# A change to a kernel

A Trainium2 kernel in Tile. Each change is traced through the code before it is run; then its result is given, and at the end why.

## The inputs

From the reference program:

~~~python
D_MODEL = 2048
BATCH = 1
SEQ = 512
DEPTH = 1
N_MIXERS = 3
PLE_DIM = 256
D_FF = 4 * D_MODEL
CHUNK = 64
EPS = 1e-6
GLA_HEADS = 4
GLA_DK = D_MODEL // 2 // GLA_HEADS
GLA_DV = D_MODEL // GLA_HEADS
GLA_GATE_RANK = 16
GLA_GATE_NORM = 16.0
HGRN_EXPAND = 128
HGRN_HEADS = D_MODEL // HGRN_EXPAND
HGRN_DK = HGRN_EXPAND
HGRN_DV = D_MODEL // HGRN_HEADS
SSM_EXPAND = 2
SSM_DINNER = SSM_EXPAND * D_MODEL
SSM_HEADDIM = 64
SSM_HEADS = SSM_DINNER // SSM_HEADDIM
SSM_GROUPS = 8
SSM_STATE = 128
SSM_CONV = 4
SSM_CONV_DIM = SSM_DINNER + 2 * SSM_GROUPS * SSM_STATE
N_GLA = len(range(0, DEPTH, N_MIXERS))
N_HGRN = len(range(1, DEPTH, N_MIXERS))
N_SSM = len(range(2, DEPTH, N_MIXERS))
kernel_name = 'hybrid_gla_hgrn2_mamba2_trunk'
~~~

The reference program's inputs, by name, type and shape:

~~~text
x: float32 [1, 512, 2048]
p: float32 [1, 1, 512, 256]
norm_mix: float32 [1, 2048]
norm_mlp: float32 [1, 2048]
norm_ple: float32 [1, 2048]
norm_final: float32 [2048]
w_up: float32 [1, 2048, 8192]
w_down: float32 [1, 8192, 2048]
w_ple_proj: float32 [1, 256, 2048]
w_ple_gate: float32 [1, 2048, 2048]
gla_w_in: float32 [1, 2048, 6160]
gla_w_gk2: float32 [1, 16, 1024]
gla_b_gk: float32 [1, 1024]
gla_gn: float32 [1, 512]
gla_w_out: float32 [1, 2048, 2048]
hgrn_lb_logits: float32 [1, 2048]
hgrn_w_in: float32 [0, 2048, 8192]
hgrn_gn: float32 [0, 128]
hgrn_w_out: float32 [0, 2048, 2048]
ssm_w_in: float32 [0, 2048, 10304]
ssm_conv_w: float32 [0, 4, 6144]
ssm_conv_b: float32 [0, 6144]
ssm_dt_bias: float32 [0, 64]
ssm_a_log: float32 [0, 64]
ssm_d: float32 [0, 64]
ssm_norm: float32 [0, 4096]
ssm_w_out: float32 [0, 4096, 2048]
~~~

## The kernel

This version passes the check below.

~~~python
from contextlib import ExitStack
import numpy as np
import concourse.bass as bass
import concourse.tile as tile
from concourse import mybir
from concourse._compat import with_exitstack
F32 = mybir.dt.float32
F32R = mybir.dt.float32r
U8 = mybir.dt.uint8
I32 = mybir.dt.int32
AF = mybir.ActivationFunctionType
ALU = mybir.AluOpType
P = 128
T = 512
D = 2048
DFF = 8192
NK = D // P
NTT = T // P
H = 4
DK = 256
DV = 512
RANK = 16
PLE = 256
EPS = 1e-6
HALVES = (64, 32, 16, 8, 4, 2, 1)
FFC = 1024
NFK = FFC // P
_INS = [
    "x", "p", "norm_mix", "norm_mlp", "norm_ple", "norm_final", "w_up", "w_down",
    "w_ple_proj", "w_ple_gate", "gla_w_in", "gla_w_gk2", "gla_b_gk", "gla_gn", "gla_w_out",
]
def shape_constants():
    ident = np.eye(P, dtype=np.float32)
    restart = np.ones((P, T), np.float32)
    restart[:, ::P] = 0.0
    s = np.arange(P)[:, None]
    c = np.arange(64)[None, :]
    masks = []
    for h in HALVES:
        lo = 2 * h * (c // h)
        m = ((s >= lo) & (s < lo + h)).astype(np.float32)
        masks.append(np.tile(m, (1, NTT)))
    masks.append(np.tile(np.eye(P, dtype=np.float32), (1, NTT)))
    return ident, restart, np.ascontiguousarray(np.concatenate(masks, axis=1))
@with_exitstack
def trunk_kernel(ctx, tc, a, out):
    nc = tc.nc
    const = ctx.enter_context(tc.tile_pool(name="const", bufs=1))
    wpool = ctx.enter_context(tc.tile_pool(name="wpool", bufs=4))
    spool = ctx.enter_context(tc.tile_pool(name="spool", bufs=34))
    small = ctx.enter_context(tc.tile_pool(name="small", bufs=8))
    mm = ctx.enter_context(tc.tile_pool(name="mm", bufs=6, space=bass.MemoryType.PSUM))
    at = ctx.enter_context(tc.tile_pool(name="at", bufs=2, space=bass.MemoryType.PSUM))
    dram = ctx.enter_context(tc.tile_pool(name="dram", bufs=1, space=bass.MemoryType.DRAM))
    def slot(shape, name, dtype=F32):
        return spool.tile(shape, dtype, tag="s", name=name)
    def tiny(shape, name):
        return small.tile(shape, F32, tag="tiny", name=name)
    def bank(name):
        return mm.tile([P, 512], F32, tag="mm", name=name)
    def abank(name):
        return at.tile([P, 512], F32, tag="at", name=name)
    ident = const.tile([P, P], F32, name="ident")
    nc.sync.dma_start(ident, a["c_ident"])
    ones = const.tile([P, P], F32, name="ones")
    nc.vector.memset(ones, 1.0)
    VOFF = {}
    vcols = const.tile([P, 64], F32, name="vcols")
    off = 0
    for n in ("norm_mix", "norm_mlp", "norm_ple", "gla_b_gk", "gla_gn"):
        VOFF[n] = off
        off += a[n].shape[1] // P
    vrows = [const.tile([n, P], F32, name=f"vrows{b}") for b, n in enumerate((16, off - 16))]
    for n in VOFF:
        k = a[n].shape[1] // P
        eng, dst = (nc.scalar, vrows[0]) if n == "norm_mix" else (nc.gpsimd, vrows[1][VOFF[n] - 16:VOFF[n] - 16 + k, :])
        eng.dma_start(dst, a[n].rearrange("o (k p) -> (o k) p", p=P))
    def vec_columns(b):
        n, o = ((16, 0), (off - 16, 16))[b]
        ps = bank(f"ps_vec{b}")
        nc.tensor.transpose(out=ps[:, :n], in_=vrows[b], identity=ident[:n, :n])
        nc.vector.tensor_copy(vcols[:, o:o + n], ps[:, :n])
    def vec(n, k):
        return vcols[:, VOFF[n] + k:VOFF[n] + k + 1]
    restart = const.tile([P, T], F32, name="restart")
    masks = const.tile([P, 256 * len(HALVES) + T], U8, name="masks")
    att_diag = const.tile([P, T], F32, name="att_diag")
    xT_d = dram.tile([NK, P, T], F32, name="xT_d")
    gated_d = dram.tile([NK, P, T], F32, name="gated_d")
    def load_w(src, shape, name):
        raw = wpool.tile(shape, F32, tag="raw", name=f"raw_{name}", bufs=3)
        nc.sync.dma_start(raw, src)
        hi = wpool.tile(shape, F32R, tag="whi", name=f"whi_{name}")
        nc.scalar.copy(hi, raw)
        lo = wpool.tile(shape, F32R, tag="wlo", name=f"wlo_{name}")
        nc.vector.tensor_tensor(out=lo, in0=raw, in1=hi.bitcast(F32), op=ALU.subtract)
        return hi, lo
    def w_rows(w, k0, nk, c0, nc_):
        return w[k0 * P:(k0 + nk) * P, c0:c0 + nc_].rearrange("(k p) c -> p k c", p=P)
    def mm3(ps, wa, wb, first, last):
        nc.tensor.matmul(ps, lhsT=wa[0], rhs=wb[0], start=first, stop=False)
        nc.tensor.matmul(ps, lhsT=wa[0], rhs=wb[1], start=False, stop=False)
        nc.tensor.matmul(ps, lhsT=wa[1], rhs=wb[0], start=False, stop=last)
    def hl(t):
        return t[:, 0, :], t[:, 1, :]
    def step(bg):
        if bg is not None:
            next(bg, None)
    def proj_a(w, k0, xs, c0, ncols, evac, bg=None, name="pa"):
        n = len(xs)
        for g in range(ncols // 256):
            pss = [bank(f"ps_{name}{g}_{i}") for i in range(2)]
            for k4 in range(n // 4):
                hi, lo = load_w(w_rows(w, k0 + 4 * k4, 4, c0 + 256 * g, 256), [P, 4, 256], f"{name}{g}_{k4}")
                for kk in range(4):
                    k = 4 * k4 + kk
                    for i in range(2):
                        s = slice(i * P, (i + 1) * P)
                        mm3(pss[i], (hi[:, kk, s], lo[:, kk, s]), hl(xs[k]), k == 0, k == n - 1)
                step(bg)
            for i in range(2):
                evac(2 * g + i, pss[i])
    def proj_b(w, xs, c0, evac, bg=None, name="pb"):
        n = len(xs)
        pss = [bank(f"ps_{name}_{t}") for t in range(NTT)]
        for k2 in range(n // 2):
            hi, lo = load_w(w_rows(w, 2 * k2, 2, c0, 512), [P, 2, 512], f"{name}_{k2}")
            for kk in range(2):
                k = 2 * k2 + kk
                for t in range(NTT):
                    s = slice(t * P, (t + 1) * P)
                    xh, xl = hl(xs[k])
                    mm3(pss[t], (xh[:, s], xl[:, s]), (hi[:, kk, :], lo[:, kk, :]), k == 0, k == n - 1)
            step(bg)
        for t in range(NTT):
            evac(t, pss[t])
    def rstd_of(ssum, n, w, name):
        ms = tiny([P, w], f"ms_{name}")
        nc.vector.tensor_scalar(out=ms, in0=ssum, scalar1=1.0 / n, scalar2=EPS, op0=ALU.mult, op1=ALU.add)
        hb = small.tile([P, w], I32, tag="tiny", name=f"hb_{name}")
        nc.vector.tensor_single_scalar(hb, ms.bitcast(I32), 1, op=ALU.arith_shift_right)
        y = tiny([P, w], f"y0_{name}")
        nc.vector.tensor_scalar(
            out=y.bitcast(I32), in0=hb, scalar1=-1.0, scalar2=float(0x5F3759DF), op0=ALU.mult, op1=ALU.add)
        for i in range(3):
            u = tiny([P, w], f"u{i}_{name}")
            nc.vector.tensor_tensor(out=u, in0=y, in1=y, op=ALU.mult)
            nc.vector.scalar_tensor_tensor(out=u, in0=ms, scalar=-0.5, in1=u, op0=ALU.mult, op1=ALU.mult)
            y2 = tiny([P, w], f"y{i + 1}_{name}")
            nc.vector.scalar_tensor_tensor(out=y2, in0=u, scalar=1.5, in1=y, op0=ALU.add, op1=ALU.mult)
            y = y2
        return y
    def token_sums(sq, name):
        ps = abank(f"ps_ts_{name}")
        for t in range(NTT):
            nc.tensor.matmul(ps[:, t:t + 1], lhsT=sq[:, t * P:(t + 1) * P], rhs=ones[:, :1], start=True, stop=True)
        return ps[:, :NTT]
    def bcast(r, dst, name):
        dg = slot([P, NTT, P], f"dg_{name}")
        nc.vector.tensor_tensor(
            out=dg, in0=ident.unsqueeze(1).broadcast_to([P, NTT, P]),
            in1=r.unsqueeze(2).broadcast_to([P, NTT, P]), op=ALU.mult)
        ps = abank(f"ps_bc_{name}")
        nc.tensor.matmul(ps, lhsT=ones, rhs=dg.rearrange("p a b -> p (a b)"), start=True, stop=True)
        nc.scalar.copy(dst, ps)
    x2 = a["x"].rearrange("o t d -> (o t) d")
    w_in = a["gla_w_in"].rearrange("o k c -> (o k) c")
    rb = const.tile([P, T], F32, name="rb")
    rtok = const.tile([P, NTT], F32, name="rtok")
    ssq = const.tile([P, 8, NTT], F32, name="ssq")
    X = [None] * NK
    def load(shape, name):
        return wpool.tile(shape, F32, tag="ld", name=name, bufs=3)
    xc = [None] * (NK // 2)
    def x_load(cc):
        xc[cc] = load([P, NTT, 256], f"x_{cc}")
        nc.sync.dma_start(xc[cc], x2[:, cc * 256:(cc + 1) * 256].rearrange("(j p) c -> p j c", p=P))
    def x_tile(k):
        ps = abank(f"ps_xT{k}")
        for j in range(NTT):
            nc.tensor.transpose(
                out=ps[:, j * P:(j + 1) * P], in_=xc[k // 2][:, j, (k % 2) * P:(k % 2 + 1) * P], identity=ident)
        if k == 0:
            vec_columns(0)
        xt = slot([P, 2, T], f"X_{k}", F32R)
        nc.scalar.activation(out=xt[:, 0, :], in_=ps, func=AF.Copy, scale=vec("norm_mix", k))
        nc.vector.scalar_tensor_tensor(
            out=xt[:, 1, :], in0=ps, scalar=vec("norm_mix", k), in1=xt[:, 0, :].bitcast(F32),
            op0=ALU.mult, op1=ALU.subtract)
        X[k] = xt
        raw = slot([P, T], f"xr_{k}")
        nc.vector.tensor_copy(raw, ps)
        nc.gpsimd.dma_start(xT_d[k], raw)
    def x_squares(cc):
        junk = slot([P, NTT, 256], f"xsq_{cc}")
        for j in range(NTT):
            nc.scalar.activation(
                out=junk[:, j, :], in_=xc[cc][:, j, :], func=AF.Square, accum_out=ssq[:, cc, j:j + 1])
    q = [None] * H
    k_ = [None] * H
    v = [None] * H
    og = [None] * H
    c_ = [None] * H
    def evac_q(h):
        q[h] = slot([P, 2, T], f"q_{h}")
        def f(i, ps):
            nc.vector.scalar_tensor_tensor(
                out=q[h][:, i, :], in0=ps, scalar=DK ** -0.5, in1=rb, op0=ALU.mult, op1=ALU.mult)
        return f
    def evac_k(h):
        k_[h] = slot([P, 2, T], f"k_{h}")
        def f(i, ps):
            nc.vector.tensor_tensor(out=k_[h][:, i, :], in0=ps, in1=rb, op=ALU.mult)
        return f
    ps_lr = bank("ps_lr")
    pss = [bank(f"ps_qk0_{i}") for i in range(4)]
    wqk = [None] * (NK // 4)
    def qk_weights(k4):
        wqk[k4] = [
            load_w(w_rows(w_in, 4 * k4, 4, 1024 * b, 256), [P, 4, 256], f"qk0_{b}_{k4}") for b in range(2)]
    def low_rank(k):
        wt = ws[k // 8][:, k % 8, :]
        if k:
            nc.tensor.matmul(ps_lr[:96, :], lhsT=wt[:, :96], rhs=X[k][:, 1, :], start=False, stop=False)
        nc.tensor.matmul(ps_lr, lhsT=wt, rhs=X[k][:, 0, :], start=k == 0, stop=k == NK - 1)
        if not k:
            nc.tensor.matmul(ps_lr[:96, :], lhsT=wt[:, :96], rhs=X[k][:, 1, :], start=False, stop=False)
    x_load(0)
    x_tile(0)
    qk_weights(0)
    x_tile(1)
    x_load(1)
    x_squares(0)
    ready = 2
    for k in range(NK):
        if k % 4 == 2 and k < NK - 2:
            qk_weights(k // 4 + 1)
        for i in range(4):
            hi, lo = wqk[k // 4][i // 2]
            s = slice((i % 2) * P, (i % 2 + 1) * P)
            mm3(pss[i], (hi[:, k % 4, s], lo[:, k % 4, s]), hl(X[k]), k == 0, k == NK - 1)
        if k == 0:
            vec_columns(1)
            lr_raw = slot([P, NK, RANK], "lr_raw")
            nc.gpsimd.dma_start(lr_raw, w_in[:, 6144:6160].rearrange("(k p) c -> p k c", p=P))
            ws = []
            for b in range(2):
                t = slot([P, NK // 2, P], f"lr_w{b}", F32R)
                nc.vector.memset(t.bitcast(F32), 0.0)
                nc.vector.tensor_copy(t, t.bitcast(F32))
                src = lr_raw[:, b * 8:(b + 1) * 8, :]
                for o in (0, 32, 64):
                    nc.scalar.copy(t[:, :, o:o + RANK], src)
                nc.vector.tensor_tensor(out=t[:, :, 96:96 + RANK], in0=src, in1=t[:, :, 0:RANK].bitcast(F32), op=ALU.subtract)
                ws.append(t)
        if k > 1:
            low_rank(k - 2)
        for _ in range(2):
            if ready < NK:
                if ready % 2 == 0 and ready // 2 + 1 < NK // 2:
                    x_load(ready // 2 + 1)
                x_tile(ready)
                if ready % 2:
                    x_squares(ready // 2)
                ready += 1
        if k == 2:
            w2_raw = slot([P, 1024], "w2_raw")
            nc.gpsimd.memset(w2_raw, 0.0)
            for b in (0, 32, 64, 96):
                nc.gpsimd.dma_start(w2_raw[b:b + RANK, :], a["gla_w_gk2"].rearrange("o r c -> (o r) c"))
            W2 = slot([P, 1024], "W2", F32R)
            nc.scalar.copy(W2, w2_raw)
            nc.vector.tensor_tensor(out=W2[64:96, :], in0=w2_raw[64:96, :], in1=W2[64:96, :].bitcast(F32), op=ALU.subtract)
            nc.gpsimd.dma_start(restart, a["c_restart"])
            nc.gpsimd.memset(att_diag, 0.0)
            nm = a["c_masks"].shape[1]
            for o in range(0, nm, 1024):
                w = min(1024, nm - o)
                mf = slot([P, w], f"mask_f{o}")
                nc.gpsimd.dma_start(mf, a["c_masks"][:, o:o + w])
                nc.gpsimd.tensor_copy(masks[:, o:o + w], mf)
        if k == NK - 4:
            ssum = tiny([P, NTT], "ssum_x")
            nc.vector.tensor_reduce(out=ssum, in_=ssq.rearrange("p c j -> p j c"), axis=mybir.AxisListType.X, op=ALU.add)
            r = rstd_of(ssum, D, NTT, "x")
            nc.vector.tensor_copy(rtok, r)
            bcast(rtok, rb, "x")
    low_rank(NK - 2)
    low_rank(NK - 1)
    fq, fk = evac_q(0), evac_k(0)
    lrs = slot([P, T], "lrs")
    nc.vector.tensor_tensor(out=lrs, in0=ps_lr, in1=rb, op=ALU.mult)
    L = slot([P, T], "L", F32R)
    nc.scalar.copy(L, lrs)
    nc.vector.tensor_tensor(out=L[32:64, :], in0=lrs[32:64, :], in1=L[32:64, :].bitcast(F32), op=ALU.subtract)
    for i in range(2):
        fq(i, pss[i])
    for i in range(2):
        fk(i, pss[2 + i])
    def decay(h):
        yield
        av = slot([P, 2, T], f"za_{h}")
        mn = slot([P, 2, T], f"zm_{h}")
        for d in range(2):
            f = 2 * h + d
            ps = bank(f"ps_z{h}_{d}")
            nc.tensor.matmul(ps, lhsT=W2[:, f * P:(f + 1) * P], rhs=L, start=True, stop=True)
            nc.scalar.activation(out=av[:, d, :], in_=ps, func=AF.Abs, bias=vec("gla_b_gk", f))
            nc.vector.tensor_scalar(
                out=mn[:, d, :], in0=ps, scalar1=vec("gla_b_gk", f), scalar2=0.0, op0=ALU.add, op1=ALU.min)
        yield
        nc.scalar.activation(out=av, in_=av, func=AF.Exp, scale=-1.0)
        nc.scalar.activation(out=av, in_=av, func=AF.Ln, bias=1.0)
        nc.vector.tensor_tensor(out=mn, in0=mn, in1=av, op=ALU.subtract)
        yield
        c_[h] = slot([P, 2, T], f"c_{h}")
        for d in range(2):
            nc.vector.tensor_tensor_scan(
                out=c_[h][:, d, :], data0=restart, data1=mn[:, d, :], initial=0.0, op0=ALU.mult, op1=ALU.add)
        yield
    def pair(t, hh):
        return t.rearrange("p d (b two h) -> p (d b) two h", two=2, h=hh)
    AH = [None] * 3
    yield_ = None
    def scores(h):
        c, qq, kk = c_[h], q[h], k_[h]
        psl = [None] * 4
        made = []
        def make(i):
            hh = HALVES[i]
            nb = 2 * T // (2 * hh)
            e = slot([P, 2, T], f"e_{h}_{i}")
            cv, ev = pair(c, hh), pair(e, hh)
            ref = cv[:, :, 0, hh - 1:hh].broadcast_to([P, nb, hh])
            nc.vector.tensor_tensor(out=ev[:, :, 0, :], in0=ref, in1=cv[:, :, 0, :], op=ALU.subtract)
            nc.vector.tensor_tensor(out=ev[:, :, 1, :], in0=cv[:, :, 1, :], in1=ref, op=ALU.subtract)
            nc.scalar.activation(out=e, in_=e, func=AF.Exp, scale=1.0 / 16)
            qt = slot([P, 2, T // 2], f"qt_{h}_{i}")
            nc.vector.tensor_tensor(
                out=qt.rearrange("p d (b h) -> p (d b) h", h=hh), in0=pair(qq, hh)[:, :, 1, :], in1=ev[:, :, 1, :],
                op=ALU.mult)
            nc.vector.tensor_tensor(out=e, in0=kk, in1=e, op=ALU.mult)
            return qt, e
        def use(i, qt, kt):
            if i % 2 == 0:
                psl[i // 2] = abank(f"ps_l_{h}_{i}")
            o = (i % 2) * 256
            for j in range(NTT):
                for d in range(2):
                    nc.tensor.matmul(
                        psl[i // 2][:, o + j * 64:o + (j + 1) * 64], lhsT=kt[:, d, j * P:(j + 1) * P],
                        rhs=qt[:, d, j * 64:(j + 1) * 64], start=d == 0, stop=d == 1)
        def put(i):
            hh = HALVES[i]
            o = (i % 2) * 256
            nc.vector.copy_predicated(
                out=att_diag.rearrange("p (b two h) -> p b two h", two=2, h=hh)[:, :, 1, :],
                mask=masks[:, i * 256:(i + 1) * 256].rearrange("p (b h) -> p b h", h=hh),
                data=psl[i // 2][:, o:o + 256].rearrange("p (b h) -> p b h", h=hh))
        n = len(HALVES)
        for i in range(n):
            made.append(make(i))
            yield
            if i:
                use(i - 1, *made[i - 1])
            if i % 2 == 0 and i:
                yield
                put(i - 2)
                put(i - 1)
        pr = slot([P, 2, T], f"pr_{h}")
        nc.vector.tensor_tensor(out=pr, in0=qq, in1=kk, op=ALU.mult)
        yield
        use(n - 1, *made[n - 1])
        for j in range(NTT):
            for d in range(2):
                nc.tensor.matmul(
                    psl[3][:, 256 + j:257 + j], lhsT=pr[:, d, j * P:(j + 1) * P], rhs=ones[:, :1],
                    start=d == 0, stop=d == 1)
        eq = slot([P, 2, T], f"eq_{h}")
        nc.scalar.activation(out=eq, in_=c, func=AF.Exp, scale=1.0 / 16)
        ek = slot([P, 2, T], f"ek_{h}")
        c3 = c.rearrange("p d (j t) -> p (d j) t", t=P)
        nc.vector.tensor_tensor(
            out=ek.rearrange("p d (j t) -> p (d j) t", t=P), in0=c3[:, :, P - 1:P].broadcast_to([P, 8, P]), in1=c3,
            op=ALU.subtract)
        nc.scalar.activation(out=ek, in_=ek, func=AF.Exp, scale=1.0 / 16)
        etot = tiny([P, 2, NTT], f"etot_{h}")
        nc.vector.tensor_copy(etot, eq.rearrange("p d (j t) -> p d j t", t=P)[:, :, :, P - 1])
        yield
        put(n - 1)
        nc.vector.copy_predicated(
            out=att_diag.rearrange("p (j t) -> p j t", t=P),
            mask=masks[:, 256 * n:256 * n + T].rearrange("p (j t) -> p j t", t=P),
            data=psl[3][:, 256:260].unsqueeze(2).broadcast_to([P, NTT, P]))
        nc.vector.tensor_tensor(out=eq, in0=qq, in1=eq, op=ALU.mult)
        nc.vector.tensor_tensor(out=ek, in0=kk, in1=ek, op=ALU.mult)
        yield
        pa, pb = abank(f"ps_off0_{h}"), abank(f"ps_off1_{h}")
        def off(dst, sj, t0, nt):
            for d in range(2):
                nc.tensor.matmul(
                    dst, lhsT=ek[:, d, sj * P:(sj + 1) * P], rhs=eq[:, d, t0 * P:(t0 + nt) * P],
                    start=d == 0, stop=d == 1)
        off(pa[:, 0:128], 0, 1, 1)
        off(pa[:, 384:512], 2, 3, 1)
        for d in range(2):
            nc.vector.tensor_scalar_mul(eq[:, d, 3 * P:], eq[:, d, 3 * P:], etot[:, d, 2:3])
            nc.vector.tensor_scalar_mul(ek[:, d, :P], ek[:, d, :P], etot[:, d, 1:2])
        yield
        off(pa[:, 128:384], 0, 2, 2)
        off(pb[:, 0:256], 1, 2, 2)
        yield
        parts = (
            (0, ((att_diag[:, 0:128], 0), (pa[:, 0:384], 128))),
            (1, ((att_diag[:, 128:256], 0), (pb[:, 0:256], 128))),
            (2, ((att_diag[:, 256:384], 0), (pa[:, 384:512], 128))),
        )
        for j, srcs in parts:
            AH[j] = slot([P, 2, T - j * P], f"AH_{h}_{j}", F32R)
            for s, o in srcs:
                w = s.shape[1]
                nc.scalar.copy(AH[j][:, 0, o:o + w], s)
                nc.vector.tensor_tensor(
                    out=AH[j][:, 1, o:o + w], in0=s, in1=AH[j][:, 0, o:o + w].bitcast(F32), op=ALU.subtract)
        yield
    G = [None] * H
    def evac_v(h):
        v[h] = [None] * NTT
        def f(t, ps):
            r = rtok[:, t:t + 1]
            if t == NTT - 1:
                vt = slot([P, DV], f"v_{h}_{t}")
                nc.scalar.activation(out=vt, in_=ps, func=AF.Copy, scale=r)
            else:
                vt = slot([P, 2, DV], f"v_{h}_{t}", F32R)
                nc.scalar.activation(out=vt[:, 0, :], in_=ps, func=AF.Copy, scale=r)
                nc.vector.scalar_tensor_tensor(
                    out=vt[:, 1, :], in0=ps, scalar=r, in1=vt[:, 0, :].bitcast(F32), op0=ALU.mult, op1=ALU.subtract)
            v[h][t] = vt
        return f
    def evac_og(h):
        G[h] = [slot([P, 2, T], f"og_{h}_{b}") for b in range(2)]
        def f(i, ps):
            g = G[h][i // 2]
            nc.vector.tensor_tensor(out=g[:, i % 2, :], in0=ps, in1=rb, op=ALU.mult)
            if i % 2:
                sg = slot([P, 2, T], f"sg_{h}_{i // 2}")
                nc.scalar.activation(out=sg, in_=g, func=AF.Sigmoid)
                for b in range(2):
                    nc.vector.scalar_tensor_tensor(
                        out=g[:, b, :], in0=sg[:, b, :], scalar=vec("gla_gn", i - 1 + b), in1=g[:, b, :],
                        op0=ALU.mult, op1=ALU.mult)
        return f
    GH = [None] * NK
    def load_gated(i):
        raw = load([P, T], f"gr_{i}")
        nc.gpsimd.dma_start(raw, gated_d[i])
        split_gated(i, raw)
    def split_gated(i, src):
        t = slot([P, 2, T], f"GH_{i}", F32R)
        nc.scalar.copy(t[:, 0, :], src)
        nc.vector.tensor_tensor(out=t[:, 1, :], in0=src, in1=t[:, 0, :].bitcast(F32), op=ALU.subtract)
        GH[i] = t
    def outputs(h):
        acc = slot([P, T], f"oacc_{h}")
        ys = [slot([P, 2, T], f"y_{h}_{b}") for b in range(2)]
        for i in range(4):
            ps = bank(f"ps_o{h}_{i}")
            s = slice(i * P, (i + 1) * P)
            for j in range(3):
                mm3(ps[:, j * P:], (v[h][j][:, 0, s], v[h][j][:, 1, s]), hl(AH[j]), j == 0, False)
            nc.tensor.matmul(ps[:, 3 * P:], lhsT=v[h][3][:, s], rhs=att_diag[:, 3 * P:], start=False, stop=True)
            if i == 0:
                nc.scalar.activation(out=acc, in_=ps, func=AF.Square)
            else:
                sq = slot([P, T], f"osq_{h}_{i}")
                nc.scalar.activation(out=sq, in_=ps, func=AF.Square)
                nc.vector.tensor_tensor(out=acc, in0=acc, in1=sq, op=ALU.add)
            nc.vector.tensor_tensor(out=ys[i // 2][:, i % 2, :], in0=ps, in1=G[h][i // 2][:, i % 2, :], op=ALU.mult)
            yield
        r = rstd_of(token_sums(acc, f"o{h}"), DV, NTT, f"o{h}")
        yield
        ro = slot([P, T], f"ro_{h}")
        bcast(r, ro, f"o{h}")
        yield
        for i in range(4):
            y = ys[i // 2][:, i % 2, :]
            nc.vector.tensor_tensor(out=y, in0=y, in1=ro, op=ALU.mult)
            if h < H - 1:
                nc.gpsimd.dma_start(gated_d[4 * h + i], y)
            else:
                split_gated(4 * h + i, y)
        yield
    def chain(*gens):
        for g in gens:
            if g is not None:
                yield from g
    def drain(g):
        for _ in g:
            pass
    for h in range(H):
        if h:
            bg = chain(outputs(h - 1), decay(h))
            proj_a(w_in, 0, X, 256 * h, 256, evac_q(h), bg, f"q{h}_")
            proj_a(w_in, 0, X, 1024 + 256 * h, 256, evac_k(h), bg, f"k{h}_")
            drain(bg)
            bg = scores(h)
        else:
            bg = chain(decay(h), scores(h))
        proj_b(w_in, X, 2048 + 512 * h, evac_v(h), bg, f"v{h}")
        proj_a(w_in, 0, X, 4096 + 512 * h, 512, evac_og(h), bg, f"og{h}_")
        drain(bg)
    bg = outputs(H - 1)
    for i in range(12):
        load_gated(i)
    drain(bg)
    h1 = [slot([P, 2, T], f"h_{i}") for i in range(NK // 2)]
    def h_of(i):
        return h1[i // 2][:, i % 2, :]
    U = [None] * NK
    acc2 = const.tile([P, T], F32, name="acc2")
    def gain_split(i, norm, first):
        t = slot([P, 2, T], f"U_{norm}_{i}", F32R)
        nc.scalar.activation(out=t[:, 0, :], in_=h_of(i), func=AF.Copy, scale=vec(norm, i))
        nc.vector.scalar_tensor_tensor(
            out=t[:, 1, :], in0=h_of(i), scalar=vec(norm, i), in1=t[:, 0, :].bitcast(F32),
            op0=ALU.mult, op1=ALU.subtract)
        U[i] = t
        if first:
            nc.scalar.activation(out=acc2, in_=h_of(i), func=AF.Square)
        else:
            sq = slot([P, T], f"sq_{norm}_{i}")
            nc.scalar.activation(out=sq, in_=h_of(i), func=AF.Square)
            nc.vector.tensor_tensor(out=acc2, in0=acc2, in1=sq, op=ALU.add)
    def evac_out(i, ps):
        xr = load([P, T], f"xres_{i}")
        nc.gpsimd.dma_start(xr, xT_d[i])
        nc.vector.tensor_tensor(out=h_of(i), in0=ps, in1=xr, op=ALU.add)
        gain_split(i, "norm_mlp", i == 0)
    w_out = a["gla_w_out"].rearrange("o k c -> (o k) c")
    proj_a(w_out, 0, GH, 0, D, evac_out, None, "wo")
    r2 = const.tile([P, T], F32, name="r2")
    bcast(rstd_of(token_sums(acc2, "mlp"), D, NTT, "mlp"), r2, "mlp")
    w_up = a["w_up"].rearrange("o k c -> (o k) c")
    w_dn = a["w_down"].rearrange("o k c -> (o k) c")
    UM = U
    U = [None] * NK
    for c in range(DFF // FFC):
        S = [None] * NFK
        def evac_up(i, ps):
            z = slot([P, T], f"z_{c}_{i}")
            nc.vector.scalar_tensor_tensor(out=z, in0=ps, scalar=0.0, in1=r2, op0=ALU.max, op1=ALU.mult)
            nc.scalar.activation(out=z, in_=z, func=AF.Square)
            t = slot([P, 2, T], f"S_{c}_{i}", F32R)
            nc.scalar.copy(t[:, 0, :], z)
            nc.vector.tensor_tensor(out=t[:, 1, :], in0=z, in1=t[:, 0, :].bitcast(F32), op=ALU.subtract)
            S[i] = t
        proj_a(w_up, 0, UM, FFC * c, FFC, evac_up, None, f"up{c}_")
        def evac_dn(i, ps):
            nc.vector.tensor_tensor(out=h_of(i), in0=h_of(i), in1=ps, op=ALU.add)
            if c == DFF // FFC - 1:
                gain_split(i, "norm_ple", i == 0)
        proj_a(w_dn, NFK * c, S, 0, D, evac_dn, None, f"dn{c}_")
    r3 = const.tile([P, NTT], F32, name="r3")
    nc.vector.tensor_copy(r3, rstd_of(token_sums(acc2, "ple"), D, NTT, "ple"))
    p_raw = slot([P, NTT, PLE], "p_raw")
    nc.gpsimd.dma_start(p_raw, a["p"].rearrange("l o (j p) c -> p (l o j) c", p=P))
    PT = []
    for k in range(PLE // P):
        ps = abank(f"ps_pT{k}")
        for j in range(NTT):
            nc.tensor.transpose(out=ps[:, j * P:(j + 1) * P], in_=p_raw[:, j, k * P:(k + 1) * P], identity=ident)
        t = slot([P, 2, T], f"PT_{k}", F32R)
        nc.scalar.copy(t[:, 0, :], ps)
        nc.vector.tensor_tensor(out=t[:, 1, :], in0=ps, in1=t[:, 0, :].bitcast(F32), op=ALU.subtract)
        PT.append(t)
    nf = [slot([P, 1024], f"nf_{b}") for b in range(2)]
    for b in range(2):
        nc.gpsimd.dma_start(
            nf[b], a["norm_final"][b * 1024:(b + 1) * 1024].rearrange("(o d) -> o d", o=1).broadcast_to([P, 1024]))
    w_pp = a["w_ple_proj"].rearrange("o k c -> (o k) c")
    w_pg = a["w_ple_gate"].rearrange("o k c -> (o k) c")
    hn = [[slot([P, 1024], f"hn_{t}_{b}") for b in range(2)] for t in range(NTT)]
    ssf = const.tile([P, NTT, 5], F32, name="ssf")
    GROUPS = ((0, 512), (512, 512), (1024, 512), (1536, 256), (1792, 256))
    def embed_weights(c0, w, gi):
        raw = load([P, 2, w], f"raw_wp{gi}")
        nc.sync.dma_start(raw, w_rows(w_pp, 0, 2, c0, w))
        hi = slot([P, 2, w], f"wph{gi}", F32R)
        nc.scalar.copy(hi, raw)
        lo = slot([P, 2, w], f"wpl{gi}", F32R)
        nc.vector.tensor_tensor(out=lo, in0=raw, in1=hi.bitcast(F32), op=ALU.subtract)
        return hi, lo
    def embed(t, gi, wp):
        c0, w = GROUPS[gi]
        ts_ = slice(t * P, (t + 1) * P)
        pp = abank(f"ps_ple{t}_{gi}")
        ph = abank(f"ps_h{t}_{gi}") if w == 512 else pp[:, w:]
        for k in range(2):
            mm3(pp[:, :w], (PT[k][:, 0, ts_], PT[k][:, 1, ts_]), (wp[0][:, k, :], wp[1][:, k, :]), k == 0, k == 1)
        for j in range(w // P):
            nc.tensor.transpose(out=ph[:, j * P:(j + 1) * P], in_=h_of(c0 // P + j)[:, ts_], identity=ident)
        return pp[:, :w], ph[:, :w]
    def finish(t, gi, psg, pp, ph):
        c0, w = GROUPS[gi]
        sg = slot([P, 512], f"gate{t}_{gi}")
        nc.scalar.activation(out=sg[:, :w], in_=psg[:, :w], func=AF.Sigmoid, scale=r3[:, t:t + 1])
        nc.vector.tensor_tensor(out=sg[:, :w], in0=sg[:, :w], in1=pp, op=ALU.mult)
        d = hn[t][c0 // 1024][:, c0 % 1024:c0 % 1024 + w]
        nc.vector.tensor_tensor(out=d, in0=sg[:, :w], in1=ph, op=ALU.add)
        nc.scalar.activation(out=sg[:, :w], in_=d, func=AF.Square, accum_out=ssf[:, t, gi:gi + 1])
        nc.vector.tensor_tensor(out=d, in0=d, in1=nf[c0 // 1024][:, c0 % 1024:c0 % 1024 + w], op=ALU.mult)
    for gi, (c0, w) in enumerate(GROUPS):
        nk = 1024 // w
        wp = embed_weights(c0, w, gi)
        if gi < len(GROUPS) - 1:
            pss = [bank(f"ps_g{gi}_{t}") for t in range(NTT)]
            for kb in range(NK // nk):
                hi, lo = load_w(w_rows(w_pg, nk * kb, nk, c0, w), [P, nk, w], f"wg{gi}_{kb}")
                for kk in range(nk):
                    k = nk * kb + kk
                    for t in range(NTT):
                        s = slice(t * P, (t + 1) * P)
                        mm3(pss[t][:, :w], (U[k][:, 0, s], U[k][:, 1, s]), (hi[:, kk, :], lo[:, kk, :]),
                            k == 0, k == NK - 1)
            for t in range(NTT):
                finish(t, gi, pss[t], *embed(t, gi, wp))
        else:
            wl = [load_w(w_rows(w_pg, nk * kb, nk, c0, w), [P, nk, w], f"wg{gi}_{kb}") for kb in range(NK // nk)]
            for t in range(NTT):
                s = slice(t * P, (t + 1) * P)
                pp, ph = embed(t, gi, wp)
                ps = bank(f"ps_g{gi}_{t}")
                for k in range(NK):
                    hi, lo = wl[k // nk]
                    mm3(ps[:, :w], (U[k][:, 0, s], U[k][:, 1, s]), (hi[:, k % nk, :], lo[:, k % nk, :]),
                        k == 0, k == NK - 1)
                finish(t, gi, ps, pp, ph)
                ssum = tiny([P, 1], f"ssf_{t}")
                nc.vector.tensor_reduce(out=ssum, in_=ssf[:, t:t + 1, :], axis=mybir.AxisListType.X, op=ALU.add)
                r = rstd_of(ssum, D, 1, f"f{t}")
                for b in range(4):
                    d = hn[t][b // 2][:, (b % 2) * 512:(b % 2 + 1) * 512]
                    if b % 2:
                        nc.scalar.activation(out=d, in_=d, func=AF.Copy, scale=r)
                    else:
                        nc.vector.tensor_scalar_mul(d, d, r)
                    nc.sync.dma_start(out[t * P:(t + 1) * P, b * 512:(b + 1) * 512], d)
def kernel(**inputs):
    import concourse.bacc as _bacc
    import concourse.tile as _tile
    from concourse.bass_utils import run_bass_kernel_spmd as _run
    nc = _bacc.Bacc("TRN2", target_bir_lowering=False, num_devices=1, dynamic_dma_scratch_size=4096)
    arrays, aps = {}, {}
    def give(name, arr):
        arr = np.ascontiguousarray(arr)
        arrays[f"in_{name}"] = arr
        aps[name] = nc.dram_tensor(
            f"in_{name}", arr.shape, mybir.dt.from_np(arr.dtype), kind="ExternalInput").ap()
    for name in _INS:
        give(name, inputs[name])
    for name, arr in zip(("c_ident", "c_restart", "c_masks"), shape_constants()):
        give(name, arr)
    out = nc.dram_tensor("out_0", (T, D), F32, kind="ExternalOutput").ap()
    with _tile.TileContext(nc) as tc:
        trunk_kernel(tc, aps, out)
    r = _run(nc, [arrays], core_ids=[0])
    return r.results[0]["out_0"].reshape(1, T, D)
~~~

## The check

Each version is built for the chip and then run in the instruction-level simulator with its race detector on. The run must end, and the outputs must be finite and agree with the reference within bounds. A version can fail by a data race, a semaphore race, a deadlock, NaN or inf, wrong values, a read of memory that it has not written, or a refusal by the build. The simulator fills memory that was never written with NaN and refuses most reads of bytes that still belong to an earlier tile. Tile gives a tile its slot at its first write; tiles of one tag take their slots in the order in which the code first writes them, while other ready work may be reordered; a deadlock over slots is found when the kernel is built.

## Change 1, to the kernel above

~~~diff
--- before.py
+++ after.py
@@ -22,7 +22,8 @@
 RANK = 16
 PLE = 256
 EPS = 1e-6
-HALVES = (64, 32, 16, 8, 4, 2, 1)
+QUARTERS = (16, 4, 1)
+REGIONS = ((0, 96), (96, 160), (160, 192))
 FFC = 1024
 NFK = FFC // P
 _INS = [
@@ -34,12 +35,13 @@
     restart = np.ones((P, T), np.float32)
     restart[:, ::P] = 0.0
     s = np.arange(P)[:, None]
-    c = np.arange(64)[None, :]
     masks = []
-    for h in HALVES:
-        lo = 2 * h * (c // h)
-        m = ((s >= lo) & (s < lo + h)).astype(np.float32)
-        masks.append(np.tile(m, (1, NTT)))
+    for h in QUARTERS:
+        m = np.zeros((P, 2, 192), np.float32)
+        for i, (a, b) in enumerate(REGIONS):
+            blk = np.arange(b - a) // ((3 - i) * h)
+            m[:, :, a:b] = ((s // (4 * h) == blk) & (s % (4 * h) // h == i))[:, None, :]
+        masks.append(m.reshape(P, -1))
     masks.append(np.tile(np.eye(P, dtype=np.float32), (1, NTT)))
     return ident, restart, np.ascontiguousarray(np.concatenate(masks, axis=1))
 @with_exitstack
@@ -47,8 +49,10 @@
     nc = tc.nc
     const = ctx.enter_context(tc.tile_pool(name="const", bufs=1))
     wpool = ctx.enter_context(tc.tile_pool(name="wpool", bufs=4))
-    spool = ctx.enter_context(tc.tile_pool(name="spool", bufs=34))
+    spool = ctx.enter_context(tc.tile_pool(name="spool", bufs=31))
     small = ctx.enter_context(tc.tile_pool(name="small", bufs=8))
+    scope = ExitStack()
+    apool = scope.enter_context(tc.tile_pool(name="apool", bufs=2))
     mm = ctx.enter_context(tc.tile_pool(name="mm", bufs=6, space=bass.MemoryType.PSUM))
     at = ctx.enter_context(tc.tile_pool(name="at", bufs=2, space=bass.MemoryType.PSUM))
     dram = ctx.enter_context(tc.tile_pool(name="dram", bufs=1, space=bass.MemoryType.DRAM))
@@ -83,7 +87,7 @@
     def vec(n, k):
         return vcols[:, VOFF[n] + k:VOFF[n] + k + 1]
     restart = const.tile([P, T], F32, name="restart")
-    masks = const.tile([P, 256 * len(HALVES) + T], U8, name="masks")
+    masks = const.tile([P, 384 * len(QUARTERS) + T], U8, name="masks")
     att_diag = const.tile([P, T], F32, name="att_diag")
     xT_d = dram.tile([NK, P, T], F32, name="xT_d")
     gated_d = dram.tile([NK, P, T], F32, name="gated_d")
@@ -318,64 +322,95 @@
             nc.vector.tensor_tensor_scan(
                 out=c_[h][:, d, :], data0=restart, data1=mn[:, d, :], initial=0.0, op0=ALU.mult, op1=ALU.add)
         yield
-    def pair(t, hh):
-        return t.rearrange("p d (b two h) -> p (d b) two h", two=2, h=hh)
     AH = [None] * 3
-    yield_ = None
     def scores(h):
         c, qq, kk = c_[h], q[h], k_[h]
-        psl = [None] * 4
-        made = []
-        def make(i):
-            hh = HALVES[i]
-            nb = 2 * T // (2 * hh)
-            e = slot([P, 2, T], f"e_{h}_{i}")
-            cv, ev = pair(c, hh), pair(e, hh)
-            ref = cv[:, :, 0, hh - 1:hh].broadcast_to([P, nb, hh])
-            nc.vector.tensor_tensor(out=ev[:, :, 0, :], in0=ref, in1=cv[:, :, 0, :], op=ALU.subtract)
-            nc.vector.tensor_tensor(out=ev[:, :, 1, :], in0=cv[:, :, 1, :], in1=ref, op=ALU.subtract)
-            nc.scalar.activation(out=e, in_=e, func=AF.Exp, scale=1.0 / 16)
-            qt = slot([P, 2, T // 2], f"qt_{h}_{i}")
-            nc.vector.tensor_tensor(
-                out=qt.rearrange("p d (b h) -> p (d b) h", h=hh), in0=pair(qq, hh)[:, :, 1, :], in1=ev[:, :, 1, :],
-                op=ALU.mult)
-            nc.vector.tensor_tensor(out=e, in0=kk, in1=e, op=ALU.mult)
-            return qt, e
-        def use(i, qt, kt):
-            if i % 2 == 0:
-                psl[i // 2] = abank(f"ps_l_{h}_{i}")
-            o = (i % 2) * 256
+        e = slot([P, 2, T], f"e64_{h}")
+        c2 = c.rearrange("p d (j two t) -> p (d j) two t", two=2, t=64)
+        k2 = kk.rearrange("p d (j two t) -> p (d j) two t", two=2, t=64)
+        q2 = qq.rearrange("p d (j two t) -> p (d j) two t", two=2, t=64)
+        e2 = e.rearrange("p two (g t) -> p two g t", t=64)
+        ref = c2[:, :, 0, 63:64].broadcast_to([P, 8, 64])
+        nc.vector.tensor_tensor(out=e2[:, 0], in0=ref, in1=c2[:, :, 0, :], op=ALU.subtract)
+        nc.vector.tensor_tensor(out=e2[:, 1], in0=c2[:, :, 1, :], in1=ref, op=ALU.subtract)
+        nc.scalar.activation(out=e, in_=e, func=AF.Exp, scale=1.0 / 16)
+        nc.vector.tensor_tensor(out=e2[:, 0], in0=k2[:, :, 0, :], in1=e2[:, 0], op=ALU.mult)
+        nc.vector.tensor_tensor(out=e2[:, 1], in0=q2[:, :, 1, :], in1=e2[:, 1], op=ALU.mult)
+        yield
+        ps = abank(f"ps_l64_{h}")
+        for j in range(NTT):
+            for d in range(2):
+                nc.tensor.matmul(
+                    ps[:64, j * 64:(j + 1) * 64], lhsT=e2[:, 0, d * NTT + j], rhs=e2[:, 1, d * NTT + j],
+                    start=d == 0, stop=d == 1)
+        def put64():
+            nc.vector.tensor_copy(
+                att_diag.rearrange("p (j t) -> p j t", t=P)[:64, :, 64:],
+                ps[:64, :256].rearrange("p (j t) -> p j t", t=64))
+        def make(n):
+            g = 4 * n
+            kt = kk
+            c4 = c.rearrange("p d (b f t) -> p (d b) f t", f=4, t=n)
+            nb = 2 * T // g
+            if n > 1:
+                kt = slot([P, 2, T], f"kt_{h}_{n}")
+                nc.vector.tensor_tensor(
+                    out=kt.rearrange("p d (b t) -> p (d b) t", t=n),
+                    in0=c.rearrange("p d (b t) -> p (d b) t", t=n)[:, :, n - 1:n].broadcast_to([P, 4 * nb, n]),
+                    in1=c.rearrange("p d (b t) -> p (d b) t", t=n), op=ALU.subtract)
+                nc.scalar.activation(out=kt, in_=kt, func=AF.Exp, scale=1.0 / 16)
+                nc.vector.tensor_tensor(out=kt, in0=kk, in1=kt, op=ALU.mult)
+            qt = apool.tile([P, 2, NTT, 192], F32, tag="qt", name=f"qt_{h}_{n}")
+            def region(i):
+                a, b = REGIONS[i]
+                return qt.rearrange("p d j x -> p (d j) x")[:, :, a:b].rearrange(
+                    "p g (b f t) -> p g b f t", f=3 - i, t=n)
+            def later(x, i):
+                return x.rearrange("p d (g b f t) -> p (d g) b f t", g=NTT, f=4, t=n)[:, :, :, i + 1:, :]
+            for i in range(3):
+                ref = c.rearrange("p d (g b f t) -> p (d g) b f t", g=NTT, f=4, t=n)[:, :, :, i:i + 1, n - 1:n]
+                nc.vector.tensor_tensor(
+                    out=region(i), in0=later(c, i), in1=ref.broadcast_to([P, 8, P // g, 3 - i, n]), op=ALU.subtract)
+            nc.scalar.activation(out=qt, in_=qt, func=AF.Exp, scale=1.0 / 16)
+            for i in range(3):
+                nc.vector.tensor_tensor(out=region(i), in0=later(qq, i), in1=region(i), op=ALU.mult)
+            return kt, qt
+        def use(n, kt, qt):
+            pss = [abank(f"ps_l{n}_{h}_{b}") for b in range(2)]
             for j in range(NTT):
                 for d in range(2):
                     nc.tensor.matmul(
-                        psl[i // 2][:, o + j * 64:o + (j + 1) * 64], lhsT=kt[:, d, j * P:(j + 1) * P],
-                        rhs=qt[:, d, j * 64:(j + 1) * 64], start=d == 0, stop=d == 1)
-        def put(i):
-            hh = HALVES[i]
-            o = (i % 2) * 256
-            nc.vector.copy_predicated(
-                out=att_diag.rearrange("p (b two h) -> p b two h", two=2, h=hh)[:, :, 1, :],
-                mask=masks[:, i * 256:(i + 1) * 256].rearrange("p (b h) -> p b h", h=hh),
-                data=psl[i // 2][:, o:o + 256].rearrange("p (b h) -> p b h", h=hh))
-        n = len(HALVES)
-        for i in range(n):
-            made.append(make(i))
+                        pss[j // 2][:, (j % 2) * 192:(j % 2 + 1) * 192], lhsT=kt[:, d, j * P:(j + 1) * P],
+                        rhs=qt[:, d, j, :], start=d == 0, stop=d == 1)
+            return pss
+        def put(n, pss):
+            m0 = 384 * QUARTERS.index(n)
+            for b in range(2):
+                for i, (x, y) in enumerate(REGIONS):
+                    def cut(t):
+                        return t.rearrange("p (g x) -> p g x", g=2)[:, :, x:y].rearrange(
+                            "p g (b f t) -> p g b f t", f=3 - i, t=n)
+                    nc.vector.copy_predicated(
+                        out=att_diag[:, b * 256:(b + 1) * 256].rearrange(
+                            "p (g b f t) -> p g b f t", g=2, f=4, t=n)[:, :, :, i + 1:, :],
+                        mask=cut(masks[:, m0:m0 + 384]), data=cut(pss[b][:, :384]))
+        made = make(QUARTERS[0])
+        yield
+        put64()
+        yield
+        for x, n in enumerate(QUARTERS):
+            pss = use(n, *made)
             yield
-            if i:
-                use(i - 1, *made[i - 1])
-            if i % 2 == 0 and i:
-                yield
-                put(i - 2)
-                put(i - 1)
+            put(n, pss)
+            if x < 2:
+                made = make(QUARTERS[x + 1])
+            yield
         pr = slot([P, 2, T], f"pr_{h}")
         nc.vector.tensor_tensor(out=pr, in0=qq, in1=kk, op=ALU.mult)
-        yield
-        use(n - 1, *made[n - 1])
-        for j in range(NTT):
-            for d in range(2):
-                nc.tensor.matmul(
-                    psl[3][:, 256 + j:257 + j], lhsT=pr[:, d, j * P:(j + 1) * P], rhs=ones[:, :1],
-                    start=d == 0, stop=d == 1)
+        nc.vector.tensor_tensor(out=pr[:, 0, :], in0=pr[:, 0, :], in1=pr[:, 1, :], op=ALU.add)
+        yield
+        psd = abank(f"ps_diag_{h}")
+        nc.tensor.matmul(psd, lhsT=ones, rhs=pr[:, 0, :], start=True, stop=True)
         eq = slot([P, 2, T], f"eq_{h}")
         nc.scalar.activation(out=eq, in_=c, func=AF.Exp, scale=1.0 / 16)
         ek = slot([P, 2, T], f"ek_{h}")
@@ -387,11 +422,7 @@
         etot = tiny([P, 2, NTT], f"etot_{h}")
         nc.vector.tensor_copy(etot, eq.rearrange("p d (j t) -> p d j t", t=P)[:, :, :, P - 1])
         yield
-        put(n - 1)
-        nc.vector.copy_predicated(
-            out=att_diag.rearrange("p (j t) -> p j t", t=P),
-            mask=masks[:, 256 * n:256 * n + T].rearrange("p (j t) -> p j t", t=P),
-            data=psl[3][:, 256:260].unsqueeze(2).broadcast_to([P, NTT, P]))
+        nc.vector.copy_predicated(out=att_diag, mask=masks[:, 384 * len(QUARTERS):], data=psd)
         nc.vector.tensor_tensor(out=eq, in0=qq, in1=eq, op=ALU.mult)
         nc.vector.tensor_tensor(out=ek, in0=kk, in1=ek, op=ALU.mult)
         yield
@@ -513,7 +544,12 @@
     bg = outputs(H - 1)
     for i in range(12):
         load_gated(i)
+        step(bg)
     drain(bg)
+    scope.close()
+    tpool = ctx.enter_context(tc.tile_pool(name="tpool", bufs=6))
+    def temp(name):
+        return tpool.tile([P, T], F32, tag="t", name=name)
     h1 = [slot([P, 2, T], f"h_{i}") for i in range(NK // 2)]
     def h_of(i):
         return h1[i // 2][:, i % 2, :]
@@ -529,7 +565,7 @@
         if first:
             nc.scalar.activation(out=acc2, in_=h_of(i), func=AF.Square)
         else:
-            sq = slot([P, T], f"sq_{norm}_{i}")
+            sq = temp(f"sq_{norm}_{i}")
             nc.scalar.activation(out=sq, in_=h_of(i), func=AF.Square)
             nc.vector.tensor_tensor(out=acc2, in0=acc2, in1=sq, op=ALU.add)
     def evac_out(i, ps):
@@ -548,7 +584,7 @@
     for c in range(DFF // FFC):
         S = [None] * NFK
         def evac_up(i, ps):
-            z = slot([P, T], f"z_{c}_{i}")
+            z = temp(f"z_{c}_{i}")
             nc.vector.scalar_tensor_tensor(out=z, in0=ps, scalar=0.0, in1=r2, op0=ALU.max, op1=ALU.mult)
             nc.scalar.activation(out=z, in_=z, func=AF.Square)
             t = slot([P, 2, T], f"S_{c}_{i}", F32R)
@@ -603,7 +639,7 @@
         return pp[:, :w], ph[:, :w]
     def finish(t, gi, psg, pp, ph):
         c0, w = GROUPS[gi]
-        sg = slot([P, 512], f"gate{t}_{gi}")
+        sg = temp(f"gate{t}_{gi}")
         nc.scalar.activation(out=sg[:, :w], in_=psg[:, :w], func=AF.Sigmoid, scale=r3[:, t:t + 1])
         nc.vector.tensor_tensor(out=sg[:, :w], in0=sg[:, :w], in1=pp, op=ALU.mult)
         d = hn[t][c0 // 1024][:, c0 % 1024:c0 % 1024 + w]
~~~

### Trace

**Step 1. The hunks in order.**
- `HALVES` (seven levels) becomes `QUARTERS = (16, 4, 1)` plus `REGIONS`.
- `shape_constants` builds masks of 3 × 384 columns plus the 512-column eye.
- `spool` goes from 34 to 31 buffers; a new `apool` (bufs=2) sits in `scope`.
- The `masks` tile goes from 2304 to 1664 bytes per partition.
- `scores` is rewritten: `e64`, `kt`, `qt` (`apool`), `ps_l64`, `pss` pairs in tag "at", `put64`, `put`, `psd`.
- The final mask step is one `copy_predicated` over `att_diag`.
- `step(bg)` is added to the `load_gated` loop.
- `scope.close()`, then `tpool` (bufs=6, [P, T] tiles).
- `sq_{norm}`, `z` and `gate` move from tag "s" to tag "t".

**Step 2. Space.** Three slots of 4096 bytes leave `spool`: 12288 bytes. `qt` is [P, 2, 4, 192] fp32 = 6144 bytes, twice = 12288. `tpool` is 6 × 2048 = 12288, opened once `apool` is closed. `masks` shrinks by 640. The SBUF total does not grow. `apool` is the last SBUF pool opened; those opened after it are PSUM and DRAM.

**Step 3. Coverage of the score blocks.** Level 64 gives s in 0..63, t in 64..127 of each 128-token tile; `put64` writes `att_diag[:64, :, 64:]`, all with s < t. Level 16 covers different quarters of one 64-block, level 4 those of one 16-block, level 1 those of one 4-block. The eye gives s = t. The lower triangle stays at the memset zero. For n=16, region 0 has 2 blocks × 3 × 16 = 96 columns, region 1 has 64, region 2 has 32, matching `REGIONS`. The mask asks `s // 64 == blk` and `s % 64 // 16 == i`, with blk counted in (3-i)·16 columns, which is the column order of `region(i)`. The products agree: exp((c_end - c_s)/16) times exp((c_t - c_end)/16). For n=1 the key factor is exp(0), so `kt = kk` is right. All exponents are at most 0.

**Step 4. Shapes and names.** `4*nb` is 4·1024/(4n) = 1024/n, the count of n-groups. `broadcast_to([P, 8, P // g, 3 - i, n])` with g = 4n gives [P, 8, 2, 3, 16] at n=16, i=0, equal to `region(0)`. The names `a, b` in `region` are local, so the dict `a` is not disturbed. `c4` is unused. The mask loads run o=0 (1024 wide) and o=1024 (640 wide), covering 1664.

**Step 5. Are the four free dimensions legal for `tensor_tensor`?** The Trainium skill (the DVE page on scalar operands and state) names a layout of three 3-D patterns. In `region(i)` the b, f, t dims are contiguous and fold into one; in `later`, (d g) folds with b, and f with t. `region` and `later` each need two free dims once folded. Whether the builder folds them is not on the printed lines, so a small doubt remains. `copy_predicated` has a single PSUM input, `data`, which is legal.

**Step 6. PSUM tag "at", two banks.** First writes run: `ps_l64`, the pair for 16, the pair for 4, the pair for 1, `psd`, then `pa`, `pb`. `put64()` is emitted before `use(16)`, and every pair is read by its `put` before the next `use`. Each accumulation group closes (d=0 start, d=1 stop) before the next group in its bank starts, so clearing of the written-bits harms nothing. `psd` sums q·k over partitions with `ones` and picks the eye; correct.

**Step 7. Slots of tag "s" in the head loop.** Base: X 16, W2, L = 18. At h=1, `outputs(0)` has v 4, AH 3, G 2 = 27, then `acc`, `ys0`, `sq`, `ys1` = 31. That is exactly full, and `sq` goes free without any later tile. In `scores(h)`: 18 + q, k, c = 21, v 4 = 25, G 2, pr, eq, ek = 30 for h=0. This fits.

**Step 8. Tag "s" in the output projection.** GH holds 16 until the last column group. Each group adds one `h_` and two `U_`: after group 4 it is 16 + 15 = 31, full. Does group 5 jam? Its `h_5` waits with two "mm" banks held; groups 6 and 7 need four more, six in all, equal to `bufs=6`. Their matmuls can finish, which frees GH. The weight splits are ready work in another pool and may go ahead. It squeezes through, with no bank to spare.

**Step 9. Tag "s" in the MLP.** Live at the start of chunk c=0: `h1`, `NK // 2` = 8 slots; `UM`, 16 slots, still read by `proj_a(w_up, 0, UM, ...)` for c=1..7. That makes 24. `evac_up` still does `t = slot([P, 2, T], f"S_{c}_{i}", F32R)` for i = 0..7, as `NFK = FFC // P` = 8. First trip: S_0_0 takes slot 25. Middle: S_0_3 takes slot 28. S_0_6 takes slot 31, the last. S_0_7 needs a 32nd.

Can anything be freed for it? The `h_` tiles are read and written by `evac_dn` and live to the end. `UM` is needed in later chunks. S_0_0..S_0_6 are read by `proj_a(w_dn, NFK * c, S, 0, D, ...)`, whose every group accumulates k = 0..7 and so reads `S[7]`. Release of S_0_0 needs the last of the eight column groups, which cannot start until earlier groups give up their "mm" banks (two a group, `bufs=6`), and even the first group needs S_0_7. The circle is closed: S_0_7 waits for a slot, the slot waits for the down matmuls, and these wait for S_0_7.

Moving `z` to `tpool` saves only the temporary. The old 34 was 32 resident plus 2; the new demand is 32 against `bufs=31`.

**Step 10. Is the count of 32 sound?** `h1` tiles are [P, 2, T] in `slot`, each first written in `evac_out` at even i. All eight exist, since token sums and `r2` need all of `acc2`. The S tiles are separate `slot` calls of 4096 bytes with one tag; none shares. Reordering cannot help, because with six "mm" banks the last column groups, which still read S_0_0..S_0_6, cannot start until the first ones finish, and these need S_0_7.

**Step 11. Remaining places.** With `step(bg)` in the loading loop, `outputs(3)` has its seven parts done within 12 steps; GH 16 plus v, AH, G at 9 and falling stays below 31, and `gated_d` 0..11 was written in earlier heads. The `tpool` temporaries are consumed at once.

**Step 12. Weighing.** The forecast is a deadlock over slots of tag "s" in the first MLP chunk, certain on every schedule and found at build. The only rival is an operand refusal over the unfolded 5-D patterns, which is merely possible. Values in the rewritten scores look right.

Verdict before the run: it deadlocks (chance of passing: 3 in 100).

### Result

The version deadlocked.

~~~text
DeadlockException: Deadlock detected!
Tile raw_wp3_15250 (needed by I-15251, InstDMACopy from kernel.py::624) is waiting for a slot of tag 'ld' of pool 'wpool' (bufs=3); all of that tag's slots are held by raw_wp0_14284, raw_wp1_14606, raw_wp2_14928.
Tile S_0_7_6280 (needed by I-6281, InstTensorCopy from kernel.py::591) is waiting for a slot of tag 's' of pool 'spool' (bufs=31); all of that tag's slots are held by S_0_0_5872, S_0_1_5878, S_0_2_6006, S_0_3_6012, S_0_4_6140, S_0_5_6146, S_0_6_6274, U_norm_mlp_0_4722, U_norm_mlp_10_5420, U_norm_mlp_11_5429, U_norm_mlp_12_5560, U_norm_mlp_13_5569, U_norm_mlp_14_5700, U_norm_mlp_15_5709, U_norm_mlp_1_4729, U_norm_mlp_2_4860, U_norm_mlp_3_4869, U_norm_mlp_4_5000, U_norm_mlp_5_5009, U_norm_mlp_6_5140, U_norm_mlp_7_5149, U_norm_mlp_8_5280, U_norm_mlp_9_5289, h_0_4588, h_1_4589, h_2_4590, h_3_4591, [cut]
Tile whi_dn0_3_1_6509 (needed by I-6510, InstTensorCopy from kernel.py::98) is waiting for a slot of tag 'whi' of pool 'wpool' (bufs=4); all of that tag's slots are held by whi_dn0_0_1_6317, whi_dn0_1_1_6381, whi_dn0_2_1_6445, whi_dn0_3_0_6479.
Tile raw_dn0_5_0_6605 (needed by I-6606, InstDMACopy from kernel.py::96) is waiting for a slot of tag 'raw' of pool 'wpool' (bufs=3); all of that tag's slots are held by raw_dn0_3_1_6507, raw_dn0_4_0_6541, raw_dn0_4_1_6571.
Tile ps_dn0_3_0_6475 (needed by I-6483, InstMatmult from kernel.py::105) is waiting for a slot of tag 'mm' of pool 'mm' (bufs=6); all of that tag's slots are held by ps_dn0_0_0_6283, ps_dn0_0_1_6284, ps_dn0_1_0_6347, ps_dn0_1_1_6348, ps_dn0_2_0_6411, ps_dn0_2_1_6412.
If the tiles on a line above must be live at the same time, raise bufs= for their tag or give some of them another tag.
  line 701, in kernel: with _tile.TileContext(nc) as tc:
~~~

## Trying a fix

Step 9 found this fault: S_0_7 is the 32nd resident tile, while the message shows tag 's' with bufs=31 (its holder list is cut). The later slip is in the PLE tail: h 8, U 16, PT 2, nf 2, wph0 and wpl0 make 30; three hn tiles precede release of h_0, giving 33. Two 4096-byte tiles need another tag.

~~~diff
--- before.py
+++ after.py
@@ -548,5 +548,7 @@
     drain(bg)
     scope.close()
-    tpool = ctx.enter_context(tc.tile_pool(name="tpool", bufs=6))
+    tpool = ctx.enter_context(tc.tile_pool(name="tpool", bufs=2))
+    def wide(shape, name, dtype):
+        return tpool.tile(shape, dtype, tag="w", name=name)
     def temp(name):
         return tpool.tile([P, T], F32, tag="t", name=name)
@@ -588,5 +590,5 @@
             nc.vector.scalar_tensor_tensor(out=z, in0=ps, scalar=0.0, in1=r2, op0=ALU.max, op1=ALU.mult)
             nc.scalar.activation(out=z, in_=z, func=AF.Square)
-            t = slot([P, 2, T], f"S_{c}_{i}", F32R)
+            t = (wide if i >= NFK - 2 else slot)([P, 2, T], f"S_{c}_{i}", F32R)
             nc.scalar.copy(t[:, 0, :], z)
             nc.vector.tensor_tensor(out=t[:, 1, :], in0=z, in1=t[:, 0, :].bitcast(F32), op=ALU.subtract)
@@ -623,7 +625,7 @@
         raw = load([P, 2, w], f"raw_wp{gi}")
         nc.sync.dma_start(raw, w_rows(w_pp, 0, 2, c0, w))
-        hi = slot([P, 2, w], f"wph{gi}", F32R)
+        hi = wide([P, 2, w], f"wph{gi}", F32R)
         nc.scalar.copy(hi, raw)
-        lo = slot([P, 2, w], f"wpl{gi}", F32R)
+        lo = wide([P, 2, w], f"wpl{gi}", F32R)
         nc.vector.tensor_tensor(out=lo, in0=raw, in1=hi.bitcast(F32), op=ALU.subtract)
         return hi, lo
~~~

The MLP now holds 24 + 6 = 30 tiles of tag 's' and two of tag 'w'. The first PLE group needs 28 + 3 = 31, exactly the buffers; later groups need at most 30. Tag 'w' takes 8192 bytes and two temporaries 4096, again 12288 in all, so space is unchanged. Two temporaries suffice because each is consumed before the next in program order. The narrow output projection was already passed; the rewritten scores' values remain untested. Chance of passing: 85 in 100.

The patched version passed the check.

The pass confirms that two tiles moved to tag 'w' break the cycle over S_0_7 within the space of the change; the patched version was not run on a chip. The patch cures the fault for the check. The PLE recount was never tested alone, since its hunks ran together with the MLP one. Given up are four of the six temporaries, hence possible overlap between neighbouring evacuations.

## Why change 1 failed

The deciding rule is in the check's statement on slots: tiles that must live together each need a slot of their tag, and no reordering of ready work removes one of them. Before the change, `bufs=34` left two slots above the MLP's residents, and in the PLE tail it left one for the gate temporary beside the residents. Moving temporaries to `tpool` lowers neither resident count, so the three slots could not all be given up.

On a chip. The build stops while the instructions are being ordered, so no program exists and nothing reaches a chip.

The trace in hindsight. The forecast was right. Step 9 decided it and named the very tile that the message reports; step 10 rightly ruled out reordering. The trace did not recount the PLE tail, where 31 slots are too few as well. Step 7 is false in "= 31. That is exactly full": `og_0_0` is last read at i = 1, before `ys[1]` is first written at i = 2, so the live count there is 30. Its count of 30 for `scores(0)` also leaves out the `sg` tile of `evac_og`, which can be live as well. The build reached S_0_7, so the tight places of steps 7 and 8 did not jam. Step 5 left the folding of the five-dimensional patterns to the builder; the patched version keeps those patterns, which settles that doubt for this check.

To carry over. When a change lowers `bufs` of a shared tag, as here because temporaries moved elsewhere, or for any other reason, recount the tiles that must be live together in every phase, later ones such as the MLP and the PLE tail included, up to the last use that releases one of them.
